# A change to a kernel

A Trainium2 kernel in Tile for eight cores. Each change is traced through the code before it is run; then its result is given, and at the end why.

## The inputs

From the reference program:

~~~python
D_MODEL = 1024
BATCH = 1
SEQ = 256
DEPTH = 1
MOBA_HEADS = 8
MOBA_HEAD_DIM = 64
MOBA_BLOCK = 256
MOBA_TOPK = 3
MOBA_Q_CHUNK = 64
RG_WIDTH = D_MODEL
RG_BLOCKS = 16
RG_BLOCK_DIM = RG_WIDTH // RG_BLOCKS
RG_CONV = 4
RG_C = 8.0
RG_A_MIN = 0.9
RG_A_MAX = 0.999
DIFF_HEADS = 4
DIFF_HEAD_DIM = 64
DIFF_Q_BLOCK = 128
D_FF = 2816
FFN_CONV = 3
N_BRANCHES = 3
RMS_EPS = 1e-6
MOBA_WIDTH = MOBA_HEADS * MOBA_HEAD_DIM
DIFF_QK_WIDTH = DIFF_HEADS * 2 * DIFF_HEAD_DIM
DIFF_V_WIDTH = DIFF_HEADS * 2 * DIFF_HEAD_DIM
IN_WIDTHS = (MOBA_WIDTH, MOBA_WIDTH, MOBA_WIDTH, DIFF_QK_WIDTH, DIFF_QK_WIDTH, DIFF_V_WIDTH, RG_WIDTH, RG_WIDTH, N_BRANCHES * D_MODEL)
IN_COLS = sum(IN_WIDTHS)
kernel_name = 'hybrid_moba_rglru_diffattn_convffn'
_first_inputs = setup_float32
_narrow_inputs = setup_float32
~~~

The reference program's inputs, by name, type and shape, before any split over the cores:

~~~text
x: bfloat16 [1, 256, 1024]
norm_mix_g: bfloat16 [1, 1024]
w_in: bfloat16 [1, 1024, 8192]
b_gate: bfloat16 [1, 3072]
rg_conv_w: bfloat16 [1, 4, 1024]
rg_conv_b: bfloat16 [1, 1024]
rg_w_a: bfloat16 [1, 16, 64, 64]
rg_b_a: bfloat16 [1, 1024]
rg_w_x: bfloat16 [1, 16, 64, 64]
rg_b_x: bfloat16 [1, 1024]
rg_lambda: bfloat16 [1, 1024]
diff_lq1: bfloat16 [1, 64]
diff_lk1: bfloat16 [1, 64]
diff_lq2: bfloat16 [1, 64]
diff_lk2: bfloat16 [1, 64]
diff_subln_g: bfloat16 [1, 128]
w_branch_a: bfloat16 [1, 512, 1024]
w_branch_b: bfloat16 [1, 1024, 1024]
w_branch_c: bfloat16 [1, 512, 1024]
w_out: bfloat16 [1, 1024, 1024]
norm_ffn_g: bfloat16 [1, 1024]
ffn_up: bfloat16 [1, 1024, 5632]
ffn_conv_w: bfloat16 [1, 3, 5632]
ffn_conv_b: bfloat16 [1, 5632]
ffn_down: bfloat16 [1, 2816, 1024]
final_norm_g: bfloat16 [1024]
~~~

## The kernel

This version passes the check below.

~~~python
import numpy as np
from concourse import mybir
import concourse.bass as bass
from concourse.replica_groups import get_cc_xor_peer_info
bf = mybir.dt.bfloat16
f32 = mybir.dt.float32
f32r = mybir.dt.float32r
ALU = mybir.AluOpType
AF = mybir.ActivationFunctionType
W8 = ("core_a", "core_b", "hbm")
GROUPS = [list(range(8))]
EPS = 1e-6
NEG = -1.0e30
LNEXP = "natural_log_exp_and_others"
GELU = "gelu_apprx_tanh_and_others"
def input_shard_spec():
    return {
        "rg_conv_w": (None, None, W8),
        "rg_conv_b": (None, W8),
        "rg_b_a": (None, W8),
        "rg_b_x": (None, W8),
        "rg_lambda": (None, W8),
        "rg_w_a": (None, W8, None, None),
        "rg_w_x": (None, W8, None, None),
        "w_branch_a": (None, None, W8),
        "w_branch_b": (None, None, W8),
        "w_branch_c": (None, None, W8),
        "w_out": (None, None, W8),
        "ffn_down": (None, W8, None),
    }
def kernel(tc, ins, outs):
    nc = tc.nc
    slopes = np.zeros((8, 128, 4), np.float32)
    for r in range(8):
        slopes[r, :, 0] = 2.0 ** -(r + 1)
        slopes[r, :, 1] = 2.0 ** (-2.0 * (r // 2 + 1))
        slopes[r, :, 2] = 1 - r % 2
        slopes[r, :, 3] = -(r % 2)
    t_slopes = nc.inline_tensor(slopes, name="c_slopes")
    gsum = np.kron(np.full((8, 8), 1.0 / 1024, np.float32), np.eye(16, dtype=np.float32))
    t_gsum = nc.inline_tensor(gsum, name="c_gsum")
    with tc.sbuf_pool(name="sb", bufs=1) as pool, tc.psum_pool(name="ps", bufs=1) as pp:
        with tc.manual_schedule():
            _body(tc, ins, outs[0], pool, pp, t_slopes, t_gsum)
def _body(tc, ins, out, pool, pp, t_slopes, t_gsum):
    nc = tc.nc
    V, A, P, T, S = nc.vector, nc.scalar, nc.gpsimd, nc.tensor, nc.sync
    cnt = [0]
    def sbt(shape, dt=f32, name=None):
        cnt[0] += 1
        return pool.tile(shape, dt, name=name or f"t{cnt[0]}")
    def ps(shape=(128, 512), dt=f32, tag="mm", bufs=4):
        cnt[0] += 1
        return pp.tile(list(shape), dt, name=f"p{cnt[0]}", tag=tag, bufs=bufs)
    def pq(shape=(128, 512), dt=f32):
        return ps(shape, dt, tag="pd")
    xt = sbt([128, 2, 1024], bf)
    xv = ins["x"][0].rearrange("(t p) d -> p t d", p=128)
    gmix = sbt([128, 8], bf)
    S.dma_start(out=xt[:, 0, :], in_=xv[:, 0, :])
    A.dma_start(out=gmix[:], in_=ins["norm_mix_g"][0].rearrange("(p k) -> p k", k=8))
    A.dma_start(out=xt[:, 1, :], in_=xv[:, 1, :])
    A.preload_act_table_set(LNEXP)
    pid = S.partition_id()
    head = S.snap(pid // 2)
    win = ins["w_in"][0].rearrange("(p k) n -> p k n", k=8)
    w_qk = sbt([128, 8, 128], bf)
    w_dqk = sbt([128, 8, 128], bf)
    w_v = sbt([128, 8, 192], bf)
    w_rx = sbt([128, 8, 128], bf)
    w_rg = sbt([128, 8, 128], bf)
    w_g = sbt([128, 3, 8, 128], bf)
    slp = sbt([128, 4], f32)
    vb = sbt([128, 8], bf)
    vb2 = sbt([128, 9], bf)
    wab = sbt([128, 2, 64], bf)
    xs = sbt([128, 2, 128], bf)
    fc = sbt([4, 704], bf)
    cw, cb = ins["ffn_conv_w"][0], ins["ffn_conv_b"]
    S.dma_start(out=w_rx[:], in_=win[:, :, bass.ds(pid * 128 + 3072, 128)])
    S.dma_start(out=wab[:, 0], in_=ins["rg_w_a"][0].rearrange("b p c -> (b p) c"))
    S.dma_start(out=wab[:, 1], in_=ins["rg_w_x"][0].rearrange("b p c -> (b p) c"))
    S.dma_start(out=w_dqk[:, :, 0:64], in_=win[:, :, bass.ds(pid * 64 + 1536, 64)])
    S.dma_start(out=w_dqk[:, :, 64:128], in_=win[:, :, bass.ds(pid * 64 + 2048, 64)])
    S.dma_start(out=w_qk[:, :, 0:64], in_=win[:, :, bass.ds(pid * 64, 64)])
    S.dma_start(out=w_qk[:, :, 64:128], in_=win[:, :, bass.ds(pid * 64 + 512, 64)])
    lqs = ("diff_lq1", "diff_lk1", "diff_lq2", "diff_lk2")
    def lq_load(i):
        S.dma_start(out=vb2[0:64, 4 + i:5 + i], in_=ins[lqs[i]].rearrange("o c -> c o"))
    S.dma_start(out=w_v[:, :, 0:64], in_=win[:, :, bass.ds(pid * 64 + 1024, 64)])
    S.dma_start(out=slp[:], in_=t_slopes[bass.ds(pid, 1), :, :].rearrange("o p c -> (o p) c"))
    lq_load(0)
    S.dma_start(out=w_v[:, :, 64:192], in_=win[:, :, bass.ds(head * 128 + 2560, 128)])
    for i in (1, 2, 3):
        lq_load(i)
    S.dma_start(out=w_rg[:], in_=win[:, :, bass.ds(pid * 128 + 4096, 128)])
    S.dma_start(out=vb2[:, 3:4], in_=ins["diff_subln_g"].rearrange("o c -> c o"))
    for i in range(3):
        S.dma_start(out=w_g[:, i], in_=win[:, :, bass.ds(pid * 128 + 5120 + i * 1024, 128)])
    S.dma_start(out=vb2[:, 0:3], in_=ins["b_gate"][0].rearrange("(i c) -> c i", i=3)[bass.ds(pid * 128, 128), :])
    w_ba = sbt([128, 4, 128], bf)
    S.dma_start(out=w_ba[:], in_=ins["w_branch_a"][0].rearrange("(p k) n -> p k n", k=4))
    w_bc = sbt([128, 4, 128], bf)
    S.dma_start(out=w_bc[:], in_=ins["w_branch_c"][0].rearrange("(h p) n -> p h n", p=128))
    w_bb = sbt([128, 8, 128], bf)
    S.dma_start(out=w_bb[:], in_=ins["w_branch_b"][0].rearrange("(p k) n -> p k n", k=8))
    blocks = [(0, 128), (128, 128), (256, 96), (352, 128), (480, 128), (608, 96)]
    w_o = sbt([128, 8, 128], bf)
    w_up = sbt([128, 8, 704], bf)
    upv = ins["ffn_up"][0].rearrange("(p k) n -> p k n", k=8)
    w_d = sbt([128, 3, 1024], bf)
    gs = sbt([128, 128], f32)
    gfin = sbt([128, 128], bf)
    zw = sbt([128, 512], bf)
    V.memset(zw[:], 0.0)
    epst = sbt([128, 1], f32)
    V.memset(epst[:], EPS)
    neghalf = sbt([128, 1], f32)
    V.memset(neghalf[:], -0.5)
    onesf = sbt([128, 128], f32)
    V.memset(onesf[:], 1.0)
    onesm = sbt([128, 1], bf)
    V.memset(onesm[:], 1.0 / 1024)
    onesd = sbt([128, 128], bf)
    V.memset(onesd[:], 1.0 / 128)
    rxp = sbt([128, 259], bf)
    V.memset(rxp[:, 0:3], 0.0)
    up = sbt([128, 6, 258], bf)
    V.memset(up[:, :, 0:2], 0.0)
    vpid = V.partition_id()
    vhalf = V.snap(vpid % 2)
    ident = sbt([128, 128], f32)
    P.memset(ident[:], 0.0)
    P.affine_select(out=ident[:], in_=ident[:], pattern=[[-1, 128]], compare_op=ALU.not_equal, fill=1.0, base=0, channel_multiplier=1)
    identb = sbt([128, 128], bf)
    P.tensor_copy(identb[:], ident[:])
    P.dma_start(out=vb[:, 7:8], in_=ins["rg_lambda"].rearrange("o c -> c o"))
    P.dma_start(out=vb[:, 0:4], in_=ins["rg_conv_w"][0].rearrange("j c -> c j"))
    P.dma_start(out=vb[:, 4:5], in_=ins["rg_conv_b"].rearrange("o c -> c o"))
    P.dma_start(out=vb[:, 5:6], in_=ins["rg_b_a"].rearrange("o c -> c o"))
    P.dma_start(out=vb[:, 6:7], in_=ins["rg_b_x"].rearrange("o c -> c o"))
    strip = sbt([128, 384], bf)
    P.iota(strip[:], [[1, 384]], base=-128, channel_multiplier=-1, allow_small_or_imprecise_dtypes=True)
    P.affine_select(out=strip[:], in_=strip[:], pattern=[[-1, 384]], compare_op=ALU.is_ge, fill=NEG, base=128, channel_multiplier=1)
    vc = sbt([128, 8], f32)
    sp = sbt([128, 7], f32)
    nb = sbt([128, 2], f32)
    P.tensor_scalar(sp[:, 1:2], vb[:, 7:8], 0.0, -2.0, ALU.max, ALU.mult)
    P.tensor_tensor(sp[:, 1:2], sp[:, 1:2], vb[:, 7:8], ALU.add)
    P.tensor_scalar(sp[:, 0:1], vb[:, 7:8], -1.0, 0.0, ALU.mult, ALU.max)
    wbd = sbt([128, 2, 128], bf)
    P.memset(wbd[:], 0.0)
    ppid = P.partition_id()
    sid = sbt([128, 2, 128], bf)
    E = sbt([128, 1024], bf)
    r_qk = sbt([128, 8, 128], f32r)
    r_dqk = sbt([128, 8, 128], f32r)
    hr = sbt([128, 8, 256], f32r)
    hb = sbt([128, 8, 256], bf)
    ya_all = sbt([128, 4, 256], bf)
    yb_all = sbt([128, 8, 256], bf)
    yc_all = sbt([128, 8, 128], bf)
    m_all = [sbt([128, 8, 128], bf) for _ in range(2)]
    x_all = [sbt([128, 8, 128], bf) for _ in range(2)]
    q_all = sbt([8, 256], f32r)
    ones8 = sbt([8, 128], f32r)
    V.tensor_copy(ones8[:], onesf[0:8, :])
    red = [sbt([128, 8, 128], bf) for _ in range(2)]
    f_all = [sbt([128, 8, 128], bf) for _ in range(2)]
    part = [sbt([128, 1024], bf) for _ in range(2)]
    o_in = sbt([128, 128], f32)
    with tc.collective(
        replica_groups=GROUPS,
        shared_outs=[ya_all[:], yb_all[:], yc_all[:], q_all[:], o_in[:]] + [t[:] for t in m_all + x_all + f_all + red],
        sems=13,
    ) as cc:
        P.tensor_copy(r_dqk[:], w_dqk[:])
        P.tensor_copy(vc[:, 4:5], vb[:, 4:5])
        P.tensor_scalar(nb[:], vb[:, 5:7], -1.0, None, ALU.mult)
        for b in range(2):
            P.tensor_copy(wbd[b * 64:(b + 1) * 64, :, b * 64:(b + 1) * 64], wab[b * 64:(b + 1) * 64])
        for i in (1, 0):
            P.tensor_scalar(sid[:, i], identb[:], slp[:, i:i + 1], None, ALU.mult)
        lpr = sbt([64, 2], f32)
        P.tensor_tensor(lpr[:, 0:1], vb2[0:64, 4:5], vb2[0:64, 5:6], ALU.mult)
        P.tensor_tensor(lpr[:, 1:2], vb2[0:64, 6:7], vb2[0:64, 7:8], ALU.mult)
        def warm(n, cols=512):
            for _ in range(n):
                w = ps()
                T.matmul(w[:, 0:cols], lhsT=zw[:, 0:128], rhs=zw[:, 0:cols], start=True, stop=True)
        warm(5)
        junk = sbt([128, 2, 1024], bf)
        ssq = sbt([128, 2], f32)
        A.activation(junk[:, 0], xt[:, 0], AF.Square, accum_out=ssq[:, 0:1])
        A.activation(junk[:, 1], xt[:, 1], AF.Square, accum_out=ssq[:, 1:2])
        xtv = xt[:].rearrange("s t (p k) -> s t k p", k=8)
        rst = sbt([128, 2], f32)
        A.activation(rst[:], ssq[:], AF.Ln, bias=epst[:], scale=1.0 / 1024)
        A.activation(rst[:], rst[:], AF.Exp, scale=-0.5)
        for t in range(2):
            for h in range(2):
                tp = pq((128, 4, 128), bf)
                for k in range(4):
                    T.transpose(tp[:, k, :], xtv[:, t, 4 * h + k, :], identb[:])
                ks = slice(4 * h, 4 * h + 4)
                V.tensor_tensor(hr[:, ks, t * 128:(t + 1) * 128], tp[:],
                                gmix[:, ks].unsqueeze(2).to_broadcast([128, 4, 128]), ALU.mult)
        warm(2)
        dr = sbt([128, 2, 128], f32)
        for t in range(2):
            A.activation(dr[:, t], ident[:], AF.Copy, scale=rst[:, t:t + 1])
        V.tensor_copy(hb[:, 0:5], hr[:, 0:5])
        A.copy(hb[:, 5:8], hr[:, 5:8])
        def proj(w, h):
            p = ps()
            for k in range(8):
                T.matmul(p[:, 0:256], lhsT=w[:, k, :], rhs=h[:, k, :], start=(k == 0), stop=(k == 7))
            return p
        dg = sbt([128, 4, 128], bf)
        V.tensor_tensor(dg[:], identb[:].unsqueeze(1).to_broadcast([128, 4, 128]),
                        vb[:, 0:4].unsqueeze(2).to_broadcast([128, 4, 128]), ALU.mult)
        p_rb = ps()
        for t in range(2):
            T.matmul(p_rb[:, t * 128:(t + 1) * 128], lhsT=onesf[:], rhs=dr[:, t], start=True, stop=True)
        rb = sbt([128, 256], f32)
        V.tensor_copy(rb[:], p_rb[:, 0:256])
        A.activation(sp[:, 1:2], sp[:, 1:2], AF.Exp)
        A.activation(sp[:, 3:4], sp[:, 1:2], AF.Ln, bias=1.0)
        p_rx = proj(w_rx, hb)
        V.tensor_tensor(rxp[:, 3:259], p_rx[:, 0:256], rb[:], ALU.mult)
        p_xr = pq()
        for j in range(4):
            T.matmul(p_xr[:, 0:256], lhsT=dg[:, j], rhs=rxp[:, j:j + 256], start=(j == 0), stop=(j == 3))
        xr = sbt([128, 256], bf)
        A.activation(xr[:], p_xr[:, 0:256], AF.Identity, bias=vc[:, 4:5])
        def part_proj(p, w, h, ks):
            for k in ks:
                T.matmul(p[:, 0:256], lhsT=w[:, k, :], rhs=h[:, k, :], start=(k == 0), stop=(k == 7))
        p_dqk = ps()
        p_ri = ps()
        part_proj(p_dqk, r_dqk, hr, range(6))
        T.matmul(p_ri[:, 0:256], lhsT=wbd[:, 0], rhs=xr[:], start=True, stop=True)
        T.matmul(p_ri[:, 256:512], lhsT=wbd[:, 1], rhs=xr[:], start=True, stop=True)
        part_proj(p_dqk, r_dqk, hr, range(6, 8))
        ri = sbt([128, 512], f32)
        A.activation(ri[:, 0:256], p_ri[:, 0:256], AF.Exp, bias=nb[:, 0:1], scale=-1.0)
        A.activation(ri[:, 256:512], p_ri[:, 256:512], AF.Exp, bias=nb[:, 1:2], scale=-1.0)
        V.tensor_scalar(sp[:, 2:3], sp[:, 1:2], 1.0, -1.0, ALU.add, ALU.add)
        V.tensor_tensor(sp[:, 2:3], sp[:, 1:2], sp[:, 2:3], ALU.subtract)
        V.tensor_tensor(sp[:, 3:4], sp[:, 2:3], sp[:, 3:4], ALU.add)
        V.tensor_tensor(sp[:, 3:4], sp[:, 0:1], sp[:, 3:4], ALU.add)
        V.tensor_scalar(sp[:, 4:5], sp[:, 3:4], -8.0, None, ALU.mult)
        V.tensor_copy(r_qk[:], w_qk[:])
        V.tensor_scalar(ri[:], ri[:], 1.0e38, 1.0, ALU.min, ALU.add)
        A.activation(ri[:], ri[:], AF.Ln)
        A.activation(ri[:], ri[:], AF.Exp, scale=-1.0)
        def qk_evac(p):
            q = sbt([64, 256], f32r)
            k = sbt([64, 256], f32r)
            V.scalar_tensor_tensor(q[:], p[0:64, 0:256], 0.125, rb[0:64, :], ALU.mult, ALU.mult)
            V.tensor_tensor(k[:], p[64:128, 0:256], rb[64:128, :], ALU.mult)
            return q, k
        def scores(q, k, i):
            s0, s1 = pq(), pq()
            T.matmul(s0[:, 0:128], lhsT=sid[:, i], rhs=strip[:, 128:256], start=True, stop=False)
            T.matmul(s0[:, 0:128], lhsT=q[:, 0:128], rhs=k[:, 0:128], start=False, stop=True)
            T.matmul(s1[:, 0:256], lhsT=sid[:, i], rhs=strip[:, 0:256], start=True, stop=False)
            T.matmul(s1[:, 0:256], lhsT=q[:, 128:256], rhs=k[:], start=False, stop=True)
            return s0, s1
        dqT, dkT = qk_evac(p_dqk)
        p_qk = ps()
        part_proj(p_qk, r_qk, hr, range(4))
        dps = scores(dqT, dkT, 1)
        part_proj(p_qk, r_qk, hr, range(4, 8))
        def sm_max(p):
            nm = sbt([128, 1], f32)
            V.tensor_reduce(nm[:], p, mybir.AxisListType.X, ALU.max, negate=True)
            return nm
        def sm_exp(p, nm, n, l):
            e = sbt([128, n], bf)
            A.activation(e[:], p, AF.Exp, bias=nm[:], accum_out=l)
            return e
        nm2 = sm_max(dps[0][:, 0:128])
        nm3 = sm_max(dps[1][:, 0:256])
        aa = sbt([128, 256], f32)
        A.activation(aa[:], ri[:, 0:256], AF.Exp, scale=sp[:, 4:5])
        ld = sbt([128, 2], f32)
        d0 = sm_exp(dps[0][:, 0:128], nm2, 128, ld[:, 0:1])
        d1 = sm_exp(dps[1][:, 0:256], nm3, 256, ld[:, 1:2])
        ix = sbt([128, 256], f32)
        P.tensor_tensor(ix[:], ri[:, 256:512], xr[:], ALU.mult)
        for i in range(2):
            P.dma_start(out=fc[0:3, i * 352:(i + 1) * 352], in_=cw[:, bass.ds(ppid * 352 + i * 2816, 352)])
            P.dma_start(out=fc[3:4, i * 352:(i + 1) * 352], in_=cb[:, bass.ds(ppid * 352 + i * 2816, 352)])
        qT, kT = qk_evac(p_qk)
        pvs = []
        def values(t):
            p = ps()
            for k in range(8):
                T.matmul(p[:, 0:192], lhsT=hb[:, k, t * 128:(t + 1) * 128], rhs=w_v[:, k, :], start=(k == 0), stop=(k == 7))
            pvs.append(p)
        values(0)
        v0 = sbt([128, 192], bf)
        v1 = sbt([128, 192], bf)
        v_sb = [v0, v1]
        p_l = ps()
        T.matmul(p_l[:, 0:2], lhsT=onesf[0:64, :], rhs=lpr[:], start=True, stop=True)
        le = sbt([128, 2], f32)
        A.activation(le[:], p_l[:, 0:2], AF.Exp)
        def probs_t(e0, e1):
            p = pq((128, 3, 128), bf)
            T.transpose(p[:, 0], e0[:], identb[:])
            T.transpose(p[:, 1], e1[:, 0:128], identb[:])
            T.transpose(p[:, 2], e1[:, 128:256], identb[:])
            t = sbt([128, 3, 128], bf)
            V.tensor_copy(t[:], p[:])
            return t
        dpt = probs_t(d0, d1)
        A.activation(v0[:], pvs[0][:, 0:192], AF.Copy, scale=rst[:, 0:1])
        aps = scores(qT, kT, 0)
        values(1)
        lam = sbt([128, 1], f32)
        V.scalar_tensor_tensor(lam[:], le[:, 0:1], 0.2, le[:, 1:2], ALU.add, ALU.subtract)
        V.tensor_scalar(lam[:], lam[:], slp[:, 3:4], slp[:, 2:3], ALU.mult, ALU.add)
        rld = sbt([128, 2], f32)
        V.reciprocal(rld[:], ld[:])
        V.tensor_scalar(rld[:], rld[:], lam[:], None, ALU.mult)
        nm0 = sm_max(aps[0][:, 0:128])
        nm1 = sm_max(aps[1][:, 0:256])
        V.tensor_scalar(v1[:], pvs[1][:, 0:192], rst[:, 1:2], None, ALU.mult)
        a2 = sbt([128, 256], f32)
        V.scalar_tensor_tensor(a2[:], aa[:], -1.0, aa[:], ALU.mult, ALU.mult)
        V.tensor_scalar(a2[:], a2[:], 1.0, 1.0e-30, ALU.add, ALU.max)
        lm = sbt([128, 2], f32)
        e0 = sm_exp(aps[0][:, 0:128], nm0, 128, lm[:, 0:1])
        e1 = sm_exp(aps[1][:, 0:256], nm1, 256, lm[:, 1:2])
        A.activation(a2[:], a2[:], AF.Ln)
        A.activation(a2[:], a2[:], AF.Exp, scale=0.5)
        p_o = pq((128, 2, 128))
        T.matmul(p_o[:, 0], lhsT=dpt[:, 0], rhs=v0[:, 64:192], start=True, stop=True)
        T.matmul(p_o[:, 1], lhsT=dpt[:, 1], rhs=v0[:, 64:192], start=True, stop=False)
        T.matmul(p_o[:, 1], lhsT=dpt[:, 2], rhs=v1[:, 64:192], start=False, stop=True)
        o_out = sbt([128, 2, 128], f32)
        for t in range(2):
            A.activation(o_out[:, t], p_o[:, t], AF.Copy, scale=rld[:, t:t + 1])
        A.preload_act_table_set(GELU)
        bb = sbt([128, 256], f32)
        P.tensor_tensor(bb[:], a2[:], ix[:], ALU.mult)
        for arm in tc.SwitchCoreId([mybir.EngineType.Pool], n=128):
            to = get_cc_xor_peer_info(arm.logical, 1)
            cc.remote_dma(o_in[:], o_out[:, 1 - arm.logical % 2, :], remote_sem=cc.sems[12], pid=to.peer_pid,
                          routing_id=to.peer_routing_id, dma_engine_mask=to.peer_dma_mask)
        cc.wait_inc(cc.sems[12], 16, acquire=[o_in[:]])
        p_rg = proj(w_rg, hb)
        rl = sbt([128, 2], f32)
        V.reciprocal(rl[:], lm[:])
        V.tensor_scalar(e0[:], e0[:], rl[:, 0:1], None, ALU.mult)
        V.tensor_scalar(e1[:], e1[:], rl[:, 1:2], None, ALU.mult)
        pt = probs_t(e0, e1)
        p_ya = ps()
        T.matmul(p_ya[0:64, 0:128], lhsT=v0[:, 0:64], rhs=pt[:, 0], start=True, stop=True)
        T.matmul(p_ya[0:64, 128:256], lhsT=v0[:, 0:64], rhs=pt[:, 1], start=True, stop=False)
        T.matmul(p_ya[0:64, 128:256], lhsT=v1[:, 0:64], rhs=pt[:, 2], start=False, stop=True)
        ya = sbt([64, 256], bf)
        A.copy(ya[:], p_ya[0:64, 0:256])
        def gate_mm(i):
            p = ps()
            for k in range(8):
                T.matmul(p[:, 0:256], lhsT=w_g[:, i, k, :], rhs=hb[:, k, :], start=(k == 0), stop=(k == 7))
            return p
        oj = sbt([128, 128], f32)
        oj2 = sbt([128, 128], f32)
        oss = sbt([128, 1], f32)
        ors = sbt([128, 1], f32)
        g8 = sbt([128, 1], f32)
        rgn = sbt([128, 256], f32)
        V.tensor_tensor(rgn[:], p_rg[:, 0:256], rb[:], ALU.mult)
        gl = sbt([128, 256], f32)
        A.activation(gl[:], rgn[:], AF.Gelu_apprx_tanh)
        hh = sbt([128, 256], f32)
        V.tensor_tensor_scan(hh[:], aa[:], bb[:], 0.0, ALU.mult, ALU.add)
        tg = sbt([128, 3, 256], f32)
        V.tensor_tensor(oj[:], o_out[:, bass.ds(vhalf, 1), :].rearrange("p o f -> p (o f)"), o_in[:], ALU.add)
        A.activation(oj2[:], oj[:], AF.Square, accum_out=oss[:])
        P.tensor_scalar(oss[:], oss[:], 1.0 / 128, EPS, ALU.mult, ALU.add)
        P.tensor_tensor(ors[:], oss[:], neghalf[:], ALU.pow)
        V.tensor_scalar(g8[:], vb2[:, 3:4], 0.8, None, ALU.mult)
        pg0 = gate_mm(0)
        pg1 = gate_mm(1)
        yb = sbt([128, 256], bf)
        V.tensor_tensor(yb[:], hh[:], gl[:], ALU.mult)
        on = sbt([128, 128], bf)
        V.tensor_scalar(on[:], oj[:], ors[:], None, ALU.mult)
        otp = pq((128, 128), bf)
        T.transpose(otp[:], on[:], identb[:])
        pg2 = gate_mm(2)
        yc = sbt([128, 128], bf)
        V.tensor_scalar(yc[:], otp[:], g8[:], None, ALU.mult)
        sm = cc.sems
        def send(i, dst, src, k=None):
            if k:
                cc.remote_dma_broadcast_einops(dst[:], src[:], remote_sem=sm[i], repeat="R (p k) f -> S (R p) k f", sizes={"k": k})
            else:
                cc.remote_dma_broadcast_einops(dst[:], src[:], remote_sem=sm[i], repeat="R p f -> S p R f")
        def recv(i, dst):
            cc.wait_inc(sm[i], 16, acquire=[dst[:]])
        send(0, ya_all, ya, 4)
        send(2, yb_all, yb, 8)
        send(1, yc_all, yc)
        P.memset(E[:], 0.0)
        P.tensor_copy(E[:, bass.ds(ppid * 128, 128)], ident[:])
        def after(t, src):
            V.tensor_copy(t, src)
        def up_load(g, kk):
            S.dma_start(out=w_up[:, kk * 4:kk * 4 + 4, g * 352:(g + 1) * 352],
                        in_=upv[:, kk * 4:kk * 4 + 4, bass.ds(pid * 352 + g * 2816, 352)])
        after(xs[0:1, 0:1, 0:1], yc[0:1, 0:1].unsqueeze(1))
        S.dma_start(out=xs[:], in_=xv[:, :, bass.ds(pid * 128, 128)])
        S.dma_start(out=vb2[:, 8:9], in_=ins["norm_ffn_g"].rearrange("o c -> c o")[bass.ds(pid * 128, 128), :])
        S.dma_start(out=w_o[:], in_=ins["w_out"][0].rearrange("(p k) n -> p k n", k=8))
        up_load(0, 0)
        hbg = sbt([128, 4], f32)
        V.tensor_scalar(hbg[:, 0:3], vb2[:, 0:3], 0.5, None, ALU.mult)
        for i, p in ((0, pg0), (1, pg1), (2, pg2)):
            V.tensor_tensor(tg[:, i], p[:, 0:256], rb[:], ALU.mult)
            A.activation(tg[:, i], tg[:, i], AF.Tanh, bias=hbg[:, i:i + 1], scale=0.5)
        A.preload_act_table_set(LNEXP)
        recv(0, ya_all)
        za = pq()
        for k in range(4):
            T.matmul(za[:, 0:256], lhsT=w_ba[:, k], rhs=ya_all[:, k], start=(k == 0), stop=(k == 3))
        ma = sbt([128, 256], f32)
        V.scalar_tensor_tensor(ma[:], tg[:, 0], 1.0, za[:, 0:256], ALU.add, ALU.mult)
        recv(2, yb_all)
        halves = [slice(0, 128), slice(128, 256)]
        zb = [ps(), ps()]
        for t in range(2):
            for k in range(8):
                T.matmul(zb[t][:, 0:128], lhsT=w_bb[:, k], rhs=yb_all[:, k, halves[t]], start=(k == 0), stop=(k == 7))
        recv(1, yc_all)
        ycv = yc_all[:].rearrange("p (h b) f -> p h b f", b=2)
        zc = [pq(), pq()]
        for t in range(2):
            for r in range(4):
                T.matmul(zc[t][:, 0:128], lhsT=w_bc[:, r], rhs=ycv[:, r, t], start=(r == 0), stop=(r == 3))
        mb = sbt([128, 256], f32)
        mc = sbt([128, 256], f32)
        mms = [sbt([128, 128], bf) for _ in range(2)]
        A_, B_ = halves
        def mulz(dst, i, z, t):
            V.scalar_tensor_tensor(dst[:, halves[t]], tg[:, i, halves[t]], 1.0, z[t][:, 0:128], ALU.add, ALU.mult)
        mabs = [sbt([128, 128], f32) for _ in range(2)]
        for t in range(2):
            mulz(mb, 1, zb, t)
            P.tensor_tensor(mabs[t][:], ma[:, halves[t]], mb[:, halves[t]], ALU.add)
        mulz(mc, 2, zc, 0)
        V.tensor_tensor(mms[0][:], mabs[0][:], mc[:, A_], ALU.add)
        mulz(mc, 2, zc, 1)
        send(3, m_all[0], mms[0], 8)
        V.tensor_tensor(mms[1][:], mabs[1][:], mc[:, B_], ALU.add)
        send(4, m_all[1], mms[1], 8)
        after(w_up[0:1, 4:5, 0:1], mms[1][0:1, 0:1].unsqueeze(1))
        up_load(0, 1)
        V.tensor_scalar(hbg[:, 3:4], vb2[:, 8:9], 0.5, None, ALU.mult)
        g2 = sbt([128, 1], f32)
        V.tensor_copy(g2[:], vb2[:, 8:9])
        xsT = sbt([128, 256], f32)
        xsg = sbt([128, 256], f32)
        xtp = pq((128, 256), bf)
        for t in range(2):
            T.transpose(xtp[:, t * 128:(t + 1) * 128], xs[:, t], identb[:])
        A.copy(xsT[:], xtp[:])
        A.activation(xsg[:], xsT[:], AF.Copy, scale=g2[:])
        fvp = ps((128, 6, 4), bf)
        for i, (o, n) in enumerate(blocks):
            T.transpose(fvp[0:n, i, :], fc[:, o:o + n], identb[0:4, 0:4])
        fv = sbt([128, 6, 4], f32)
        V.memset(fv[:], 0.0)
        fvb = fvp[:].rearrange("p (g i) c -> p g i c", g=2)
        fvs = fv[:].rearrange("p (g i) c -> p g i c", g=2)
        V.tensor_copy(fvs[:, :, 0:2], fvb[:, :, 0:2])
        V.tensor_copy(fvs[0:96, :, 2], fvb[0:96, :, 2])
        sq = sbt([128, 256], bf)
        x1 = sbt([128, 256], bf)
        for t in range(2):
            recv(3 + t, m_all[t])
            px = ps()
            for k in range(8):
                T.matmul(px[:, 0:128], lhsT=w_o[:, k], rhs=m_all[t][:, k], start=(k == 0), stop=(k == 7))
            xg = sbt([128, 128], bf)
            V.scalar_tensor_tensor(xg[:], px[:, 0:128], hbg[:, 3:4], xsg[:, halves[t]], ALU.mult, ALU.add)
            send(5 + t, x_all[t], xg, 8)
            V.scalar_tensor_tensor(x1[:, halves[t]], px[:, 0:128], 0.5, xsT[:, halves[t]], ALU.mult, ALU.add)
            A.activation(sq[:, halves[t]], x1[:, halves[t]], AF.Square)
        after(w_up[0:1, 0:1, 352:353], x1[0:1, 255:256].unsqueeze(1))
        up_load(1, 0)
        pds = [pq() for _ in range(4)]
        psst = ps()
        parts = [(0, 0, 512, pds[0][:], A), (0, 512, 512, pds[1][:], V),
                 (1, 512, 512, pds[2][:], V), (1, 0, 256, pds[3][:, 0:256], A), (1, 256, 256, psst[:, 256:512], A)]
        def resid(ps_):
            for t, c, n, p, _ in ps_:
                T.matmul(p, lhsT=x1[:, halves[t]], rhs=E[:, c:c + n], start=True, stop=False)
        resid(parts[0:3])
        pq1 = ps()
        T.matmul(pq1[0:1, 0:256], lhsT=onesm[:], rhs=sq[:], start=True, stop=True)
        resid(parts[3:4])
        qrow = sbt([1, 256], f32r)
        V.tensor_copy(qrow[:], pq1[0:1, 0:256])
        after(w_up[0:1, 4:5, 352:353], sq[0:1, 255:256].unsqueeze(1))
        up_load(1, 1)
        cc.remote_dma_broadcast_einops(q_all[:], qrow[:], remote_sem=sm[7], repeat="R p f -> S (R p) f")
        S.dma_start(out=w_d[:, 0:2, :], in_=ins["ffn_down"][0, 0:256, :].rearrange("(i p) n -> p i n", p=128))
        S.dma_start(out=w_d[0:96, 2, :], in_=ins["ffn_down"][0, 256:352, :])
        S.dma_start(out=gs[:], in_=t_gsum[:, :])
        S.dma_start(out=gfin[:], in_=ins["final_norm_g"][:].rearrange("(c f) -> c f", c=8).unsqueeze(1).to_broadcast([8, 16, 128]))
        fd = sbt([128, 3, 3, 128], bf)
        for i in range(3):
            for j in range(3):
                V.tensor_scalar(fd[:, i, j], identb[:], fv[:, 3 + i, j:j + 1], None, ALU.mult)
        rbf = sbt([128, 256], f32)
        def upmm(ii, pu, ts=(0, 1)):
            o, n = blocks[ii]
            for t in ts:
                for k in range(8):
                    T.matmul(pu[0:n, halves[t]], lhsT=w_up[:, k, o:o + n], rhs=x_all[t][:, k], start=(k == 0), stop=(k == 7))
        def evac(ii, pu):
            n = blocks[ii][1]
            V.tensor_tensor(up[0:n, ii, 2:258], pu[0:n, 0:256], rbf[0:n, :], ALU.mult)
        pgs = [ps(), ps(), ps()]
        pug = [p[:, 0:256] for p in pgs]
        pss = psst[:, 0:256]
        recv(5, x_all[0])
        for i in range(3):
            upmm(i, pug[i], (0,))
        recv(7, q_all)
        T.matmul(pss, lhsT=ones8[:], rhs=q_all[:], start=True, stop=True)
        A.activation(rbf[:], pss, AF.Ln, bias=epst[:])
        A.activation(rbf[:], rbf[:], AF.Exp, scale=-0.5)
        A.preload_act_table_set(GELU)
        recv(6, x_all[1])
        for i in range(3):
            upmm(i, pug[i], (1,))
        puv = []
        for i in range(3):
            pu = ps()
            upmm(3 + i, pu)
            puv.append(pu)
        tt = [sbt([128, 256], f32) for _ in range(3)]
        uu = [sbt([128, 256], f32) for _ in range(3)]
        gg = [sbt([128, 256], bf) for _ in range(3)]
        def g1(i):
            n = blocks[i][1]
            V.tensor_scalar(tt[i][0:n], up[0:n, i, 0:256], fv[0:n, i, 0:1], None, ALU.mult)
        def g2c(i):
            n = blocks[i][1]
            V.scalar_tensor_tensor(uu[i][0:n], up[0:n, i, 1:257], fv[0:n, i, 1:2], tt[i][0:n], ALU.mult, ALU.add)
        t3 = sbt([128, 256], f32)
        def taps(i):
            n = blocks[i][1]
            for j, d in ((0, tt[i]), (1, uu[i]), (2, t3)):
                A.activation(d[0:n], up[0:n, i, j:j + 256], AF.Copy, scale=fv[0:n, i, j:j + 1])
            P.tensor_tensor(tt[i][0:n], tt[i][0:n], uu[i][0:n], ALU.add)
            P.tensor_tensor(tt[i][0:n], tt[i][0:n], t3[0:n], ALU.add)
        def gl(i):
            n = blocks[i][1]
            A.activation(gg[i][0:n], tt[i][0:n], AF.Gelu_apprx_tanh, bias=fv[0:n, i, 3:4])
        def g3(i):
            n = blocks[i][1]
            V.scalar_tensor_tensor(tt[i][0:n], up[0:n, i, 2:258], fv[0:n, i, 2:3], uu[i][0:n], ALU.mult, ALU.add)
            A.activation(gg[i][0:n], tt[i][0:n], AF.Gelu_apprx_tanh, bias=fv[0:n, i, 3:4])
        def g1a(i):
            n = blocks[i][1]
            A.activation(tt[i][0:n], up[0:n, i, 0:256], AF.Copy, scale=fv[0:n, i, 0:1])
        evac(0, pug[0])
        evac(1, pug[1])
        g1(0)
        evac(2, pug[2])
        g1a(1)
        taps(2)
        g2c(0)
        evac(3, puv[0])
        g3(0)
        g2c(1)
        evac(4, puv[1])
        g3(1)
        gl(2)
        evac(5, puv[2])
        act = []
        def conv(i):
            n = blocks[i][1]
            pc = ps()
            for j in range(3):
                T.matmul(pc[0:n, 0:256], lhsT=fd[0:n, i, j, 0:n], rhs=up[0:n, 3 + i, j:j + 256], start=(j == 0), stop=(j == 2))
            return pc
        def glu(i, pc):
            n = blocks[i][1]
            av = sbt([128, 256], bf)
            V.scalar_tensor_tensor(av[0:n], pc[0:n, 0:256], fv[0:n, 3 + i, 3:4], gg[i][0:n], ALU.add, ALU.mult)
            act.append(av)
        pcs = [conv(i) for i in range(3)]
        for i in range(3):
            glu(i, pcs[i])
        def down(j, i):
            t, c, m, p, _ = parts[j]
            n = blocks[i][1]
            T.matmul(p, lhsT=act[i][0:n, halves[t]], rhs=w_d[0:n, i, c:c + m], start=False, stop=(i == 2))
        def out_part(j):
            t, c, m, p, eng = parts[j]
            if eng is A:
                A.copy(part[t][:, c:c + m], p)
            else:
                V.tensor_copy(part[t][:, c:c + m], p)
        def scatter(t):
            cc.remote_dma_broadcast_einops(
                red[t][:], part[t][:], remote_sem=sm[8 + t], rearrange="R (S q) (c f) -> S (c q) R f", sizes={"c": 8})
        for i in range(3):
            down(0, i)
            down(1, i)
        out_part(0)
        A.preload_act_table_set("sqrt_and_others")
        out_part(1)
        scatter(0)
        for j in (2, 3, 4):
            if j == 4:
                resid(parts[4:])
            for i in range(3):
                down(j, i)
            out_part(j)
        scatter(1)
        gsr = sbt([128, 128], f32r)
        V.tensor_copy(gsr[:], gs[:])
        warm(2)
        fss = [sbt([128, 1], f32r) for _ in range(2)]
        frs = [sbt([128, 1], f32) for _ in range(2)]
        fj = sbt([128, 128], f32)
        fos = [sbt([128, 128], bf) for _ in range(2)]
        prs = [ps(), ps()]
        pfs = [ps(), ps()]
        def sums(t, rs):
            for r in rs:
                T.matmul(prs[t][:, 0:128], lhsT=identb[:], rhs=red[t][:, r], start=(r == 0), stop=(r == 7))
        def squares(t):
            with nc.allow_low_precision(reason="accumulates in float32, stored as the float32r matmul operand"):
                A.activation(fj[:], prs[t][:, 0:128], AF.Square, accum_out=fss[t][:, 0:1])
        def finish(t):
            A.activation(frs[t][:], pfs[t][:, 0:1], AF.Sqrt, bias=epst[:])
            V.reciprocal(frs[t][:], frs[t][:])
            V.scalar_tensor_tensor(fos[t][:], prs[t][:, 0:128], frs[t][:], gfin[:], ALU.mult, ALU.mult)
        def total(t):
            T.matmul(pfs[t][:, 0:1], lhsT=gsr[:], rhs=fss[t][:], start=True, stop=True)
        cc.wait_inc(sm[8], 16, acquire=[red[0][:]])
        sums(0, range(8))
        squares(0)
        cc.wait_inc(sm[9], 16, acquire=[red[1][:]])
        sums(1, range(5))
        total(0)
        sums(1, range(5, 8))
        finish(0)
        squares(1)
        total(1)
        finish(1)
        for arm in tc.SwitchCoreId([mybir.EngineType.Pool, mybir.EngineType.SP], n=128):
            r = arm.logical % 8
            to = get_cc_xor_peer_info(arm.logical, r)
            masks = [get_cc_xor_peer_info(arm.logical - r + q, q).peer_dma_mask for q in range(8)]
            arrivals = sum(bin(m).count("1") for m in masks)
            for t in range(2):
                pieces = [([bass.Src(fos[t][c * 16:(c + 1) * 16, :])],
                           [bass.Dst(f_all[t][r * 16:(r + 1) * 16, c, :], rid=to.peer_routing_id, pnc=to.peer_pid, write_sem=sm[10 + t].sem)])
                          for c in range(8)]
                cc.remote_dma_fused([bass.RemoteDMATransfer(dma_engine_mask=to.peer_dma_mask, pieces=pieces)])
            if r == 0:
                for t in range(2):
                    cc.wait_inc(sm[10 + t], arrivals, acquire=[f_all[t][:]])
                    S.dma_start(out=out[0, t * 128:(t + 1) * 128, :], in_=f_all[t][:].rearrange("p c f -> p (c f)"))
~~~

## The check

Each version is built for the chip and then run in the instruction-level simulator with its race detector on. The run must end, and the outputs must be finite and agree with the reference within bounds. A version can fail by a data race, a semaphore race, a deadlock, NaN or inf, wrong values, a read of memory that it has not written, or a refusal by the build. The simulator fills memory that was never written with NaN and refuses most reads of bytes that still belong to an earlier tile. Tile gives a tile its slot at its first write; tiles of one tag take their slots in the order in which the code first writes them, while other ready work may be reordered; a deadlock over slots is found when the kernel is built.

## Change 1, to the kernel above

~~~diff
--- before.py
+++ after.py
@@ -104,6 +104,9 @@
     S.dma_start(out=w_bc[:], in_=ins["w_branch_c"][0].rearrange("(h p) n -> p h n", p=128))
     w_bb = sbt([128, 8, 128], bf)
     S.dma_start(out=w_bb[:], in_=ins["w_branch_b"][0].rearrange("(p k) n -> p k n", k=8))
+    for i in range(2):
+        S.dma_start(out=fc[0:3, i * 352:(i + 1) * 352], in_=cw[:, bass.ds(pid * 352 + i * 2816, 352)])
+        S.dma_start(out=fc[3:4, i * 352:(i + 1) * 352], in_=cb[:, bass.ds(pid * 352 + i * 2816, 352)])
     blocks = [(0, 128), (128, 128), (256, 96), (352, 128), (480, 128), (608, 96)]
     w_o = sbt([128, 8, 128], bf)
     w_up = sbt([128, 8, 704], bf)
@@ -179,6 +182,11 @@
         P.tensor_scalar(nb[:], vb[:, 5:7], -1.0, None, ALU.mult)
         for b in range(2):
             P.tensor_copy(wbd[b * 64:(b + 1) * 64, :, b * 64:(b + 1) * 64], wab[b * 64:(b + 1) * 64])
+        P.tensor_scalar(sp[:, 2:3], sp[:, 1:2], 1.0, -1.0, ALU.add, ALU.add)
+        P.tensor_tensor(sp[:, 2:3], sp[:, 1:2], sp[:, 2:3], ALU.subtract)
+        P.tensor_tensor(sp[:, 3:4], sp[:, 2:3], sp[:, 3:4], ALU.add)
+        P.tensor_tensor(sp[:, 3:4], sp[:, 0:1], sp[:, 3:4], ALU.add)
+        P.tensor_scalar(sp[:, 4:5], sp[:, 3:4], -8.0, None, ALU.mult)
         for i in (1, 0):
             P.tensor_scalar(sid[:, i], identb[:], slp[:, i:i + 1], None, ALU.mult)
         lpr = sbt([64, 2], f32)
@@ -245,15 +253,7 @@
         ri = sbt([128, 512], f32)
         A.activation(ri[:, 0:256], p_ri[:, 0:256], AF.Exp, bias=nb[:, 0:1], scale=-1.0)
         A.activation(ri[:, 256:512], p_ri[:, 256:512], AF.Exp, bias=nb[:, 1:2], scale=-1.0)
-        V.tensor_scalar(sp[:, 2:3], sp[:, 1:2], 1.0, -1.0, ALU.add, ALU.add)
-        V.tensor_tensor(sp[:, 2:3], sp[:, 1:2], sp[:, 2:3], ALU.subtract)
-        V.tensor_tensor(sp[:, 3:4], sp[:, 2:3], sp[:, 3:4], ALU.add)
-        V.tensor_tensor(sp[:, 3:4], sp[:, 0:1], sp[:, 3:4], ALU.add)
-        V.tensor_scalar(sp[:, 4:5], sp[:, 3:4], -8.0, None, ALU.mult)
         V.tensor_copy(r_qk[:], w_qk[:])
-        V.tensor_scalar(ri[:], ri[:], 1.0e38, 1.0, ALU.min, ALU.add)
-        A.activation(ri[:], ri[:], AF.Ln)
-        A.activation(ri[:], ri[:], AF.Exp, scale=-1.0)
         def qk_evac(p):
             q = sbt([64, 256], f32r)
             k = sbt([64, 256], f32r)
@@ -263,138 +263,143 @@
         def scores(q, k, i):
             s0, s1 = pq(), pq()
             T.matmul(s0[:, 0:128], lhsT=sid[:, i], rhs=strip[:, 128:256], start=True, stop=False)
+            T.matmul(s1[:, 0:256], lhsT=sid[:, i], rhs=strip[:, 0:256], start=True, stop=False)
             T.matmul(s0[:, 0:128], lhsT=q[:, 0:128], rhs=k[:, 0:128], start=False, stop=True)
-            T.matmul(s1[:, 0:256], lhsT=sid[:, i], rhs=strip[:, 0:256], start=True, stop=False)
             T.matmul(s1[:, 0:256], lhsT=q[:, 128:256], rhs=k[:], start=False, stop=True)
             return s0, s1
-        dqT, dkT = qk_evac(p_dqk)
-        p_qk = ps()
-        part_proj(p_qk, r_qk, hr, range(4))
-        dps = scores(dqT, dkT, 1)
-        part_proj(p_qk, r_qk, hr, range(4, 8))
-        def sm_max(p):
-            nm = sbt([128, 1], f32)
-            V.tensor_reduce(nm[:], p, mybir.AxisListType.X, ALU.max, negate=True)
-            return nm
-        def sm_exp(p, nm, n, l):
-            e = sbt([128, n], bf)
-            A.activation(e[:], p, AF.Exp, bias=nm[:], accum_out=l)
-            return e
-        nm2 = sm_max(dps[0][:, 0:128])
-        nm3 = sm_max(dps[1][:, 0:256])
-        aa = sbt([128, 256], f32)
-        A.activation(aa[:], ri[:, 0:256], AF.Exp, scale=sp[:, 4:5])
-        ld = sbt([128, 2], f32)
-        d0 = sm_exp(dps[0][:, 0:128], nm2, 128, ld[:, 0:1])
-        d1 = sm_exp(dps[1][:, 0:256], nm3, 256, ld[:, 1:2])
-        ix = sbt([128, 256], f32)
-        P.tensor_tensor(ix[:], ri[:, 256:512], xr[:], ALU.mult)
-        for i in range(2):
-            P.dma_start(out=fc[0:3, i * 352:(i + 1) * 352], in_=cw[:, bass.ds(ppid * 352 + i * 2816, 352)])
-            P.dma_start(out=fc[3:4, i * 352:(i + 1) * 352], in_=cb[:, bass.ds(ppid * 352 + i * 2816, 352)])
-        qT, kT = qk_evac(p_qk)
-        pvs = []
-        def values(t):
-            p = ps()
-            for k in range(8):
-                T.matmul(p[:, 0:192], lhsT=hb[:, k, t * 128:(t + 1) * 128], rhs=w_v[:, k, :], start=(k == 0), stop=(k == 7))
-            pvs.append(p)
-        values(0)
-        v0 = sbt([128, 192], bf)
-        v1 = sbt([128, 192], bf)
-        v_sb = [v0, v1]
-        p_l = ps()
-        T.matmul(p_l[:, 0:2], lhsT=onesf[0:64, :], rhs=lpr[:], start=True, stop=True)
-        le = sbt([128, 2], f32)
-        A.activation(le[:], p_l[:, 0:2], AF.Exp)
-        def probs_t(e0, e1):
+        def sm_max(s_):
+            out_ = []
+            for p, n in zip(s_, (128, 256)):
+                nm = sbt([128, 1], f32)
+                V.tensor_reduce(nm[:], p[:, 0:n], mybir.AxisListType.X, ALU.max, negate=True)
+                out_.append(nm)
+            return out_
+        def sm_exp(s_, nm, l):
+            es = []
+            for t, n in enumerate((128, 256)):
+                e = sbt([128, n], bf)
+                A.activation(e[:], s_[t][:, 0:n], AF.Exp, bias=nm[t][:], accum_out=l[:, t:t + 1])
+                es.append(e)
+            return es
+        def probs_tp(e):
             p = pq((128, 3, 128), bf)
-            T.transpose(p[:, 0], e0[:], identb[:])
-            T.transpose(p[:, 1], e1[:, 0:128], identb[:])
-            T.transpose(p[:, 2], e1[:, 128:256], identb[:])
+            T.transpose(p[:, 0], e[0][:], identb[:])
+            T.transpose(p[:, 1], e[1][:, 0:128], identb[:])
+            T.transpose(p[:, 2], e[1][:, 128:256], identb[:])
+            return p
+        def probs_evac(p):
             t = sbt([128, 3, 128], bf)
             V.tensor_copy(t[:], p[:])
             return t
-        dpt = probs_t(d0, d1)
-        A.activation(v0[:], pvs[0][:, 0:192], AF.Copy, scale=rst[:, 0:1])
+        def values(p, t, ks):
+            for k in ks:
+                T.matmul(p[:, 0:192], lhsT=hb[:, k, t * 128:(t + 1) * 128], rhs=w_v[:, k, :], start=(k == 0), stop=(k == 7))
+        v0 = sbt([128, 192], bf)
+        v1 = sbt([128, 192], bf)
+        aa = sbt([128, 256], f32)
+        a2 = sbt([128, 256], f32)
+        bb = sbt([128, 256], f32)
+        ix = sbt([128, 256], f32)
+        le = sbt([128, 2], f32)
+        lam = sbt([128, 1], f32)
+        ld = sbt([128, 2], f32)
+        lm = sbt([128, 2], f32)
+        rld = sbt([128, 2], f32)
+        rl = sbt([128, 2], f32)
+        o_out = sbt([128, 2, 128], f32)
+        rgn = sbt([128, 256], f32)
+        gl = sbt([128, 256], f32)
+        hh = sbt([128, 256], f32)
+        ya = sbt([64, 256], bf)
+        yb = sbt([128, 256], bf)
+        yc = sbt([128, 128], bf)
+        oj = sbt([128, 128], f32)
+        oj2 = sbt([128, 128], f32)
+        on = sbt([128, 128], bf)
+        oss = sbt([128, 1], f32)
+        ors = sbt([128, 1], f32)
+        g8 = sbt([128, 1], f32)
+        tg = sbt([128, 3, 256], f32)
+        dqT, dkT = qk_evac(p_dqk)
+        p_qk = proj(r_qk, hr)
+        dps = scores(dqT, dkT, 1)
+        V.tensor_scalar(ri[:], ri[:], 1.0e38, 1.0, ALU.min, ALU.add)
+        qT, kT = qk_evac(p_qk)
+        nmd = sm_max(dps)
+        pv0 = ps()
+        values(pv0, 0, range(8))
+        d = sm_exp(dps, nmd, ld)
+        V.reciprocal(ri[:], ri[:])
+        p_l = ps()
+        T.matmul(p_l[:, 0:2], lhsT=onesf[0:64, :], rhs=lpr[:], start=True, stop=True)
+        A.activation(le[:], p_l[:, 0:2], AF.Exp)
+        A.activation(v0[:], pv0[:, 0:192], AF.Copy, scale=rst[:, 0:1])
+        A.activation(aa[:], ri[:, 0:256], AF.Exp, scale=sp[:, 4:5])
+        P.tensor_tensor(ix[:], ri[:, 256:512], xr[:], ALU.mult)
         aps = scores(qT, kT, 0)
-        values(1)
-        lam = sbt([128, 1], f32)
+        nmm = sm_max(aps)
+        pv1 = ps()
+        values(pv1, 1, range(4))
+        dtp = probs_tp(d)
+        values(pv1, 1, range(4, 8))
+        dpt = probs_evac(dtp)
         V.scalar_tensor_tensor(lam[:], le[:, 0:1], 0.2, le[:, 1:2], ALU.add, ALU.subtract)
         V.tensor_scalar(lam[:], lam[:], slp[:, 3:4], slp[:, 2:3], ALU.mult, ALU.add)
-        rld = sbt([128, 2], f32)
         V.reciprocal(rld[:], ld[:])
         V.tensor_scalar(rld[:], rld[:], lam[:], None, ALU.mult)
-        nm0 = sm_max(aps[0][:, 0:128])
-        nm1 = sm_max(aps[1][:, 0:256])
-        V.tensor_scalar(v1[:], pvs[1][:, 0:192], rst[:, 1:2], None, ALU.mult)
-        a2 = sbt([128, 256], f32)
+        V.tensor_scalar(v1[:], pv1[:, 0:192], rst[:, 1:2], None, ALU.mult)
+        e = sm_exp(aps, nmm, lm)
         V.scalar_tensor_tensor(a2[:], aa[:], -1.0, aa[:], ALU.mult, ALU.mult)
         V.tensor_scalar(a2[:], a2[:], 1.0, 1.0e-30, ALU.add, ALU.max)
-        lm = sbt([128, 2], f32)
-        e0 = sm_exp(aps[0][:, 0:128], nm0, 128, lm[:, 0:1])
-        e1 = sm_exp(aps[1][:, 0:256], nm1, 256, lm[:, 1:2])
-        A.activation(a2[:], a2[:], AF.Ln)
-        A.activation(a2[:], a2[:], AF.Exp, scale=0.5)
+        p_rg = ps()
+        part_proj(p_rg, w_rg, hb, range(3))
         p_o = pq((128, 2, 128))
         T.matmul(p_o[:, 0], lhsT=dpt[:, 0], rhs=v0[:, 64:192], start=True, stop=True)
         T.matmul(p_o[:, 1], lhsT=dpt[:, 1], rhs=v0[:, 64:192], start=True, stop=False)
         T.matmul(p_o[:, 1], lhsT=dpt[:, 2], rhs=v1[:, 64:192], start=False, stop=True)
-        o_out = sbt([128, 2, 128], f32)
+        part_proj(p_rg, w_rg, hb, range(3, 8))
         for t in range(2):
             A.activation(o_out[:, t], p_o[:, t], AF.Copy, scale=rld[:, t:t + 1])
+        A.activation(a2[:], a2[:], AF.Ln)
+        A.activation(a2[:], a2[:], AF.Exp, scale=0.5)
         A.preload_act_table_set(GELU)
-        bb = sbt([128, 256], f32)
-        P.tensor_tensor(bb[:], a2[:], ix[:], ALU.mult)
         for arm in tc.SwitchCoreId([mybir.EngineType.Pool], n=128):
             to = get_cc_xor_peer_info(arm.logical, 1)
             cc.remote_dma(o_in[:], o_out[:, 1 - arm.logical % 2, :], remote_sem=cc.sems[12], pid=to.peer_pid,
                           routing_id=to.peer_routing_id, dma_engine_mask=to.peer_dma_mask)
         cc.wait_inc(cc.sems[12], 16, acquire=[o_in[:]])
-        p_rg = proj(w_rg, hb)
-        rl = sbt([128, 2], f32)
+        P.tensor_tensor(bb[:], a2[:], ix[:], ALU.mult)
         V.reciprocal(rl[:], lm[:])
-        V.tensor_scalar(e0[:], e0[:], rl[:, 0:1], None, ALU.mult)
-        V.tensor_scalar(e1[:], e1[:], rl[:, 1:2], None, ALU.mult)
-        pt = probs_t(e0, e1)
+        for t in range(2):
+            V.tensor_scalar(e[t][:], e[t][:], rl[:, t:t + 1], None, ALU.mult)
+        etp = probs_tp(e)
+        V.tensor_tensor(rgn[:], p_rg[:, 0:256], rb[:], ALU.mult)
+        pt = probs_evac(etp)
+        def gate_mm(p, i, ks):
+            for k in ks:
+                T.matmul(p[:, 0:256], lhsT=w_g[:, i, k, :], rhs=hb[:, k, :], start=(k == 0), stop=(k == 7))
+        pg0, pg1 = ps(), ps()
+        gate_mm(pg0, 0, range(4))
         p_ya = ps()
         T.matmul(p_ya[0:64, 0:128], lhsT=v0[:, 0:64], rhs=pt[:, 0], start=True, stop=True)
         T.matmul(p_ya[0:64, 128:256], lhsT=v0[:, 0:64], rhs=pt[:, 1], start=True, stop=False)
         T.matmul(p_ya[0:64, 128:256], lhsT=v1[:, 0:64], rhs=pt[:, 2], start=False, stop=True)
-        ya = sbt([64, 256], bf)
+        gate_mm(pg0, 0, range(4, 8))
         A.copy(ya[:], p_ya[0:64, 0:256])
-        def gate_mm(i):
-            p = ps()
-            for k in range(8):
-                T.matmul(p[:, 0:256], lhsT=w_g[:, i, k, :], rhs=hb[:, k, :], start=(k == 0), stop=(k == 7))
-            return p
-        oj = sbt([128, 128], f32)
-        oj2 = sbt([128, 128], f32)
-        oss = sbt([128, 1], f32)
-        ors = sbt([128, 1], f32)
-        g8 = sbt([128, 1], f32)
-        rgn = sbt([128, 256], f32)
-        V.tensor_tensor(rgn[:], p_rg[:, 0:256], rb[:], ALU.mult)
-        gl = sbt([128, 256], f32)
+        V.tensor_scalar(g8[:], vb2[:, 3:4], 0.8, None, ALU.mult)
+        V.tensor_tensor(oj[:], o_out[:, bass.ds(vhalf, 1), :].rearrange("p o f -> p (o f)"), o_in[:], ALU.add)
         A.activation(gl[:], rgn[:], AF.Gelu_apprx_tanh)
-        hh = sbt([128, 256], f32)
-        V.tensor_tensor_scan(hh[:], aa[:], bb[:], 0.0, ALU.mult, ALU.add)
-        tg = sbt([128, 3, 256], f32)
-        V.tensor_tensor(oj[:], o_out[:, bass.ds(vhalf, 1), :].rearrange("p o f -> p (o f)"), o_in[:], ALU.add)
         A.activation(oj2[:], oj[:], AF.Square, accum_out=oss[:])
         P.tensor_scalar(oss[:], oss[:], 1.0 / 128, EPS, ALU.mult, ALU.add)
         P.tensor_tensor(ors[:], oss[:], neghalf[:], ALU.pow)
-        V.tensor_scalar(g8[:], vb2[:, 3:4], 0.8, None, ALU.mult)
-        pg0 = gate_mm(0)
-        pg1 = gate_mm(1)
-        yb = sbt([128, 256], bf)
+        V.tensor_tensor_scan(hh[:], aa[:], bb[:], 0.0, ALU.mult, ALU.add)
         V.tensor_tensor(yb[:], hh[:], gl[:], ALU.mult)
-        on = sbt([128, 128], bf)
+        gate_mm(pg1, 1, range(8))
         V.tensor_scalar(on[:], oj[:], ors[:], None, ALU.mult)
         otp = pq((128, 128), bf)
         T.transpose(otp[:], on[:], identb[:])
-        pg2 = gate_mm(2)
-        yc = sbt([128, 128], bf)
+        pg2 = ps()
+        gate_mm(pg2, 2, range(8))
         V.tensor_scalar(yc[:], otp[:], g8[:], None, ALU.mult)
         sm = cc.sems
         def send(i, dst, src, k=None):
~~~

### Trace

1. Hunks in order.
 - a: four `fc` loads are issued from `S` with `pid`, before `blocks`.
 - b: five column operations on `sp` are added on `P`, just after the `wbd` copies at the head of the collective block.
 - c: the five `V` operations on `sp` go away, as do the min/add, `Ln` and `Exp` on `ri`.
 - d: `scores` opens both groups (`s0`, `s1`) before either is closed.
 - e: the softmax, transpose and value helpers are reshaped, and their tiles are declared together.
 - f: `ri` gets `V.reciprocal`, after the min/add.
 - g: `p_rg`, `pv1` and `pg0` are filled in two parts, with other matmuls between.
 - h: `bb` moves behind the wait on `cc.sems[12]`; `rgn`, `hh` and `yb` shift; the old `P` loads of `fc` go.

2. Hunk a. `fc` is `sbt([4, 704], bf)`, declared above. For i=0 columns 0 to 351 are filled, for i=1 columns 352 to 703, rows 0:3 from `cw` and row 3:4 from `cb`. `pid` comes from `S.partition_id()` and is used on `S`. The source offset is pid*352 + i*2816, as `ppid` gave. The readers are the `fvp` transposes, far later, so the writer precedes them. `ppid` still has its use in `E[:, bass.ds(ppid * 128, 128)]`.

3. Hunk b. Is every column written before it is read? Before the block, these lines write `sp`:
 - `P.tensor_scalar(sp[:, 1:2], vb[:, 7:8], 0.0, -2.0, ...)` and `P.tensor_tensor(sp[:, 1:2], ...)` write column 1, which then holds -|lambda|.
 - `P.tensor_scalar(sp[:, 0:1], vb[:, 7:8], -1.0, 0.0, ...)` writes column 0.
 No line writes columns 2 to 6 by then.

4. The five added lines by hand.
 - `P.tensor_scalar(sp[:, 2:3], sp[:, 1:2], 1.0, -1.0, ALU.add, ALU.add)` reads column 1 and writes column 2. Finite.
 - `P.tensor_tensor(sp[:, 2:3], sp[:, 1:2], sp[:, 2:3], ALU.subtract)` reads 1 and 2. Finite.
 - `P.tensor_tensor(sp[:, 3:4], sp[:, 2:3], sp[:, 3:4], ALU.add)` reads column 3. Who wrote it?
 The only other writer is `A.activation(sp[:, 3:4], sp[:, 1:2], AF.Ln, bias=1.0)`. It stands after `V.tensor_copy(rb[:], p_rb[:, 0:256])`, and no hunk moves it. The added block stands before `lpr`, `warm(5)` and the `Square` activations, so well ahead of it.

5. Could scheduling put the `Ln` first all the same? Dependencies follow the order in which the code traces accesses. The `P` read of column 3 comes first and the `A` write second, so the edge is write-after-read: `A` has to wait for `P`. The `A` `Exp` on column 1 likewise waits for the `P` reads of that column. The body also runs under `tc.manual_schedule()`. Nothing makes the read see the `Ln` result.

6. What does column 3 hold then? `sp` is a single tile under its own name in a pool with `bufs=1`, and its bytes in columns 2 to 6 have no earlier write, so they carry the simulator's NaN fill. The slot itself exists, because columns 0 and 1 have been written. The third added line yields NaN in all 128 rows; the fourth keeps it; `P.tensor_scalar(sp[:, 4:5], sp[:, 3:4], -8.0, None, ALU.mult)` puts NaN in column 4.

7. Is column 4 rewritten later? The `V` line that computed it was removed in hunk c. The `Ln` rewrites column 3 afterwards, but nothing reads that column again. `A.activation(aa[:], ri[:, 0:256], AF.Exp, scale=sp[:, 4:5])` uses the NaN scale, so `aa` is NaN throughout; `hh`, `yb` and `yb_all` follow. Even without a NaN fill, the term would lack log(1+exp(-|lambda|)), and column 1 would be used before its exponential.

8. Hunks c and f: `ri` is clamped to at most 1e38, has 1 added, and is then inverted by `V.reciprocal`, finite for the values shown. Its readers `aa` and `ix` are traced after the reciprocal. This is the sigmoid that the `Ln`/`Exp` pair gave.

9. Hunk d: two groups are open at once, but in two `pq()` tiles, each of [128, 512] float32, which is a full 2 KiB bank. The Trainium skill's page on PSUM has `first_mm` clear bits only within the written bank and quadrants, so neither group clears the other's.

10. Tag `pd`, four slots, in first-write order: four `tp` in 0 to 3, `p_xr` 0, `dps` 1 and 2, `aps` 3 and 0, `dtp` 1, `p_o` 2, then `etp` and `otp`. `dtp` needs `dps[0]`, whose last reader is `d = sm_exp(dps, nmd, ld)`, traced earlier. `aps[0]` is released by `e = sm_exp(aps, nmm, lm)`, traced ahead of `etp`. `aps[1]` is released by the same call, ahead of `otp` too. No cycle.

11. Tag `mm`, in first-write order from `p_dqk`: `p_dqk`, `p_ri`, `p_qk`, `pv0`, `p_l`, `pv1`, `p_rg`, `pg0`. `p_ya` is written before `pg1`, and `pg2` after both. Releasing readers are `le` for `p_l`, `v1` for `pv1` and `rgn` for `p_rg`, each traced ahead of the new first writes. `pv0` is released by `v0`, also traced earlier. This closes too.

12. Hunks g and h: the split ranges (0 to 2 then 3 to 7, and 0 to 3 then 4 to 7) keep start at k=0 and stop at k=7, and the matmuls between target other banks. The exchange through `cc.sems[12]` sends before it waits on every core, and `bb` depends on `a2` and `ix` only, so its new place delays `hh` without a cycle. New `P` operands are all in SBUF.

13. Weighing. The certain fault is the third added `P` line: it reads `sp[:, 3:4]` before the only earlier-stage producer, the `Ln`, has run, on every schedule. The underlying cause is an unwritten read (G), but the tile owns its slot and no earlier tile held the bytes, so the read is met as the NaN fill, which goes into `sp[:, 4:5]` and `aa`. The forecast is NaN on the way, with G the close alternative in naming. No race, deadlock or refusal was found ahead of it.

Verdict before the run: it produces NaN or inf (chance of passing: 3 in 100).

### Result

The version read memory that it had not written, or went out of bounds.

~~~text
concourse.bass_interp.WorkerFailure: Worker process crashed during simulation: 1 (exit code 1), 2 (exit code 1), 3 (exit code 1), 4 (exit code 1), 5 (exit code 1), 6 (exit code 1), 7 (exit code 1), 8 (exit code 1)
Worker 1 raised RuntimeError: Attempt to read data for sbuf tensor t35_193 (id: 40) accessed memory that's uninitialized
(The other workers' errors are in this exception's `raised`, and on stderr.)
~~~

## Trying a fix

Step 4 found it. All eight workers name `t35_193`; `sp` is the 35th `sbt` call, hence `t35`, and the unwritten bytes are column 3, read by the third added `P` line. The `P` block must follow the `Ln`; there it stays off `V`, and `sid` and `lpr` precede it.

~~~diff
--- before.py
+++ after.py
@@ -183,9 +183,4 @@
         for b in range(2):
             P.tensor_copy(wbd[b * 64:(b + 1) * 64, :, b * 64:(b + 1) * 64], wab[b * 64:(b + 1) * 64])
-        P.tensor_scalar(sp[:, 2:3], sp[:, 1:2], 1.0, -1.0, ALU.add, ALU.add)
-        P.tensor_tensor(sp[:, 2:3], sp[:, 1:2], sp[:, 2:3], ALU.subtract)
-        P.tensor_tensor(sp[:, 3:4], sp[:, 2:3], sp[:, 3:4], ALU.add)
-        P.tensor_tensor(sp[:, 3:4], sp[:, 0:1], sp[:, 3:4], ALU.add)
-        P.tensor_scalar(sp[:, 4:5], sp[:, 3:4], -8.0, None, ALU.mult)
         for i in (1, 0):
             P.tensor_scalar(sid[:, i], identb[:], slp[:, i:i + 1], None, ALU.mult)
@@ -235,4 +230,9 @@
         A.activation(sp[:, 1:2], sp[:, 1:2], AF.Exp)
         A.activation(sp[:, 3:4], sp[:, 1:2], AF.Ln, bias=1.0)
+        P.tensor_scalar(sp[:, 2:3], sp[:, 1:2], 1.0, -1.0, ALU.add, ALU.add)
+        P.tensor_tensor(sp[:, 2:3], sp[:, 1:2], sp[:, 2:3], ALU.subtract)
+        P.tensor_tensor(sp[:, 3:4], sp[:, 2:3], sp[:, 3:4], ALU.add)
+        P.tensor_tensor(sp[:, 3:4], sp[:, 0:1], sp[:, 3:4], ALU.add)
+        P.tensor_scalar(sp[:, 4:5], sp[:, 3:4], -8.0, None, ALU.mult)
         p_rx = proj(w_rx, hb)
         V.tensor_tensor(rxp[:, 3:259], p_rx[:, 0:256], rb[:], ALU.mult)
~~~

The `P` lines now read column 1 after its `Exp` and column 3 after the `Ln`, and column 4 is written before `aa` reads it. `P` waits there for `A`, whose two activations need only earlier `P` work, so no cycle arises. No tile or slot is added. The remaining risk is a second fault in the reshaped softmax, gate and exchange order, which the stop at `sp` would have hidden; the slot counts of both PSUM tags close by hand. Chance of passing: 88 in 100.

The patched version was refused by the build.

~~~text
(Matmult: I-1023)Source Kernel "test_kernel:timed_kernel"File "kernel.py",line 656 [INTERNAL_ERROR] [NCC_IXCG864] ISA check failed - Please open a support ticket at https:/issues/new. You may also be able to obtain more information using the 'XLA_IR_DEBUG' and 'XLA_HLO_DEBUG' environment variables.
~~~

### A second try, on top of the first

The unwritten read is gone; a second fault that it hid now shows. Counted from the hunk headers, line 656 is `T.matmul(pfs[t][:, 0:1], lhsT=gsr[:], rhs=fss[t][:], ...)` in `total`: the chip's instruction check refuses `Matmult` `I-1023`. Change 1 edits neither that line nor its shapes. A changed address of `gsr` or of the one-column `fss` may be the trigger; the message names no field. Both operands are float32r. The repair can supply operands whose legality rests on nothing stricter than element alignment. Plain float32 does: `gs` already holds the matrix and `fss` can collect float32 sums. The `p_rb` and `p_l` matmuls already use float32. Moving tiles about would only change the address by chance.

~~~diff
--- before.py
+++ after.py
@@ -634,8 +634,6 @@
             out_part(j)
         scatter(1)
-        gsr = sbt([128, 128], f32r)
-        V.tensor_copy(gsr[:], gs[:])
         warm(2)
-        fss = [sbt([128, 1], f32r) for _ in range(2)]
+        fss = [sbt([128, 1], f32) for _ in range(2)]
         frs = [sbt([128, 1], f32) for _ in range(2)]
         fj = sbt([128, 128], f32)
@@ -654,5 +652,5 @@
             V.scalar_tensor_tensor(fos[t][:], prs[t][:, 0:128], frs[t][:], gfin[:], ALU.mult, ALU.mult)
         def total(t):
-            T.matmul(pfs[t][:, 0:1], lhsT=gsr[:], rhs=fss[t][:], start=True, stop=True)
+            T.matmul(pfs[t][:, 0:1], lhsT=gs[:], rhs=fss[t][:], start=True, stop=True)
         cc.wait_inc(sm[8], 16, acquire=[red[0][:]])
         sums(0, range(8))
~~~

The refused instruction loses both float32r operands and reads the same finite values as float32, so the sums are no less exact. `gs` is loaded by DMA and its reader then waits for that load. One tile less is allocated, and PSUM slots stay as they were. The risk is that the unnamed field is something else, such as the single column, or that the simulator, not reached by this build, finds a further fault in the reordered middle section. Chance of passing: 73 in 100.

The patched version passed the check.

The last run confirms both patches together, though the patched version was not run on a chip. The `sp` block now follows the `Ln`, which cures the unwritten read; its early place on `P` is given up, and so is float32r in `total`. Try 2's "a second fault that it hid" does not hold: the failing version had reached the simulator, past the build. A build refusal could not show that "The unwritten read is gone". For the same reason change 1's reordered first writes cannot by themselves be the trigger. The address remains a guess. The first try's "All eight workers name `t35_193`" goes beyond the message: all eight crashed, but only worker 1's error is printed.

## Why change 1 failed

The checker's rule decides it: a `P.tensor_tensor` read of unwritten bytes fails. Before the change the five operations ran on `V` after the `Ln`.

The refusal of the first try is a separate matter. The build tests each instruction as encoded. `total` passed with float32r operands in the kernel above, was refused after the first try, and passed with float32; which field was illegal is not shown.

On a chip (not run), harm follows from the code. Column 4 would come from stale bytes, would use column 1 before its `Exp`, and would lack the log term, so the scale for `aa` would be wrong.

The trace in hindsight. The forecast had the place right and the symptom wrong: the simulator refused the read itself, and no NaN was reported. Steps 3 to 5 decided it, by asking who had written column 3 before the third added line.

Step 13, "the read is met as the NaN fill", is false. Step 6, "The third added line yields NaN in all 128 rows", falls with it, and so does the NaN that steps 6 and 7 pass on to column 4, `aa`, `hh`, `yb` and `yb_all`.

Step 4, "The only other writer", miscounts: the fourth added line also writes `sp[:, 3:4]`, though only after the read.

The patched version, which keeps the order of first writes of steps 10 and 11, passed. The trace did not look at whether the chip's instruction check would accept `total`, which the first try then met.

To carry over. When a chain of small in-place column operations is moved earlier, check for each column it reads, including one it also overwrites, that its producer is still traced before it. A tile with some columns written does not make its other columns readable.
